# Zero-fill of the expert slot buffer moved from the attention stage to the state-space stage of layer 1, issued from the scalar queue with a quarter-width source

A Trainium2 kernel in raw Bass, reviewed for correctness before it was run.

## The reference

~~~python
import math
import jax, jax.numpy as jnp
from jax import lax
import numpy as np
D_MODEL = 1024
BATCH = 1
SEQ = 128
DEPTH = 2
DEC_BATCH = 1
DEC_SEQ = 512
PAST_LEN = 128
GRID_W = 64
D_MIX = D_MODEL
SSD_WIDTH = D_MIX // 2
SSD_HEAD_DIM = 64
SSD_HEADS = SSD_WIDTH // SSD_HEAD_DIM
SSD_GROUPS = 2
SSD_STATE = 64
SSD_CONV = 5
SSD_CHUNK = 128
SSD_XBC = SSD_WIDTH + 2 * SSD_GROUPS * SSD_STATE
MLA_WIDTH = D_MIX - SSD_WIDTH
MLA_V_DIM = 64
MLA_HEADS = MLA_WIDTH // MLA_V_DIM
MLA_NOPE_DIM = 64
MLA_ROPE_DIM = 32
MLA_Q_RANK = 384
MLA_KV_RANK = 256
ROPE_THETA = 10000.0
Q_BLOCK = 128
D_FF = 2816
N_EXPERTS = 8
TOP_K = 2
D_FF_EXPERT = 1408
N_DENSE_LAYERS = (DEPTH + 1) // 2
N_MOE_LAYERS = DEPTH // 2
N_MOD = 6
EPS = 1e-6
IN_COLS = SSD_WIDTH + SSD_XBC + 2 * SSD_HEADS + MLA_Q_RANK + MLA_KV_RANK + MLA_ROPE_DIM
kernel_name = "hybrid_ssd_mla_prefix_diffusion_step"
def rms_norm(x, g):
    xf = x.astype(jnp.float32)
    y = xf * lax.rsqrt(jnp.mean(xf * xf, axis=-1, keepdims=True) + EPS)
    return (y * g.astype(jnp.float32)).astype(x.dtype)
def centred_depthwise_conv(u, w, b):
    pad = SSD_CONV // 2
    length = u.shape[1]
    up = jnp.pad(u, ((0, 0), (pad, pad), (0, 0)))
    out = b
    for k in range(SSD_CONV):
        out = out + up[:, k:k + length] * w[k]
    return out
def ssd_chunked(x, dt, a, bm, cm, h0):
    b, length, nh, p = x.shape
    n = bm.shape[-1]
    q = SSD_CHUNK
    nc = length // q
    xc = x.reshape(b, nc, q, nh, p)
    bc = bm.reshape(b, nc, q, nh, n)
    cc = cm.reshape(b, nc, q, nh, n)
    dtc = dt.reshape(b, nc, q, nh)
    la = jnp.cumsum((dtc * a).astype(jnp.float32), axis=2)
    lower = jnp.tril(jnp.ones((q, q), dtype=bool))[:, :, None]
    seg = la[:, :, :, None, :] - la[:, :, None, :, :]
    decay = jnp.exp(jnp.where(lower, seg, -jnp.inf)).astype(x.dtype)
    scores = jnp.einsum('bcthn,bcshn->bctsh', cc, bc) * decay * dtc[:, :, None, :, :]
    y_intra = jnp.einsum('bctsh,bcshp->bcthp', scores, xc)
    to_end = jnp.exp(la[:, :, -1:, :] - la).astype(x.dtype)
    chunk_states = jnp.einsum('bcshn,bcsh,bcshp->bchpn', bc, to_end * dtc, xc)
    chunk_decay = jnp.exp(la[:, :, -1, :]).astype(x.dtype)
    def step(h, inp):
        st, dec = inp
        return h * dec[:, :, None, None] + st, h
    h_final, h_start = lax.scan(step, h0, (jnp.moveaxis(chunk_states, 1, 0), jnp.moveaxis(chunk_decay, 1, 0)))
    h_start = jnp.moveaxis(h_start, 0, 1)
    y_inter = jnp.einsum('bcthn,bchpn->bcthp', cc, h_start) * jnp.exp(la).astype(x.dtype)[..., None]
    return (y_intra + y_inter).reshape(b, length, nh, p), h_final
def axial_rope_tables(n_tokens, dtype):
    rows = n_tokens // GRID_W
    row = jnp.repeat(jnp.arange(rows, dtype=jnp.float32), GRID_W)
    col = jnp.tile(jnp.arange(GRID_W, dtype=jnp.float32), rows)
    half = MLA_ROPE_DIM // 2
    inv = ROPE_THETA ** (-jnp.arange(0, half, 2, dtype=jnp.float32) / half)
    ar = row[:, None] * inv[None, :]
    ac = col[:, None] * inv[None, :]
    ang = jnp.concatenate([ar, ar, ac, ac], axis=-1)
    return jnp.cos(ang).astype(dtype), jnp.sin(ang).astype(dtype)
def apply_axial_rope(u, cos, sin):
    r1, r2, c1, c2 = jnp.split(u, 4, axis=-1)
    rot = jnp.concatenate([-r2, r1, -c2, c1], axis=-1)
    return u * cos + rot * sin
def blocked_attention(q, k, v):
    b, lq, nh, dqk = q.shape
    scale = dqk ** -0.5
    qb = jnp.moveaxis(q.reshape(b, lq // Q_BLOCK, Q_BLOCK, nh, dqk), 1, 0)
    def one_block(qblk):
        s = jnp.einsum('bqhd,bkhd->bhqk', qblk, k).astype(jnp.float32) * scale
        pr = jax.nn.softmax(s, axis=-1).astype(v.dtype)
        return jnp.einsum('bhqk,bkhd->bqhd', pr, v)
    out = lax.map(one_block, qb)
    return jnp.moveaxis(out, 0, 1).reshape(b, lq, nh, v.shape[-1])
def token_mixers(h, w_in, conv_w, conv_b, dt_bias, a_log, d_skip, ssd_norm, q_norm, w_uq, kv_norm, w_ukv,
                 mla_norm, w_out, ctx):
    b, length, _ = h.shape
    proj = h @ w_in
    s1 = SSD_WIDTH
    s2 = s1 + SSD_XBC
    s3 = s2 + 2 * SSD_HEADS
    s4 = s3 + MLA_Q_RANK
    s5 = s4 + MLA_KV_RANK
    z, xbc, dt_raw, cq, ckv, k_rope = jnp.split(proj, [s1, s2, s3, s4, s5], axis=-1)
    xbc = jax.nn.silu(centred_depthwise_conv(xbc, conv_w, conv_b))
    xs, bm, cm = jnp.split(xbc, [SSD_WIDTH, SSD_WIDTH + SSD_GROUPS * SSD_STATE], axis=-1)
    xs = xs.reshape(b, length, SSD_HEADS, SSD_HEAD_DIM)
    rep = SSD_HEADS // SSD_GROUPS
    bm = jnp.repeat(bm.reshape(b, length, SSD_GROUPS, SSD_STATE), rep, axis=2)
    cm = jnp.repeat(cm.reshape(b, length, SSD_GROUPS, SSD_STATE), rep, axis=2)
    dt = jax.nn.softplus(dt_raw.reshape(b, length, 2, SSD_HEADS) + dt_bias)
    a = -jnp.exp(a_log.astype(jnp.float32))
    if ctx is None:
        h0 = jnp.zeros((b, 2, SSD_HEADS, SSD_HEAD_DIM, SSD_STATE), h.dtype)
    else:
        h0 = ctx[2]
    y_f, h_f = ssd_chunked(xs, dt[:, :, 0], a[0], bm, cm, h0[:, 0])
    flip = lambda u: jnp.flip(u, axis=1)
    y_b, h_b = ssd_chunked(flip(xs), flip(dt[:, :, 1]), a[1], flip(bm), flip(cm), h0[:, 1])
    y_ssd = y_f + flip(y_b) + d_skip[:, None] * xs
    y_ssd = y_ssd * jax.nn.silu(z.reshape(b, length, SSD_HEADS, SSD_HEAD_DIM))
    y_ssd = rms_norm(y_ssd.reshape(b, length, SSD_WIDTH), ssd_norm)
    q = (rms_norm(cq, q_norm) @ w_uq).reshape(b, length, MLA_HEADS, MLA_NOPE_DIM + MLA_ROPE_DIM)
    q_nope, q_rope = jnp.split(q, [MLA_NOPE_DIM], axis=-1)
    ckv_n = rms_norm(ckv, kv_norm)
    if ctx is None:
        ckv_all, kr_all = ckv_n, k_rope
    else:
        cos, sin = axial_rope_tables(length, h.dtype)
        q_rope = apply_axial_rope(q_rope, cos[:, None, :], sin[:, None, :])
        kr_lat = apply_axial_rope(k_rope, cos, sin)
        ckv_all = jnp.concatenate([ctx[0], ckv_n], axis=1)
        kr_all = jnp.concatenate([ctx[1], kr_lat], axis=1)
    n_keys = ckv_all.shape[1]
    kv = (ckv_all @ w_ukv).reshape(b, n_keys, MLA_HEADS, MLA_NOPE_DIM + MLA_V_DIM)
    k_nope, v = jnp.split(kv, [MLA_NOPE_DIM], axis=-1)
    k_full = jnp.concatenate(
        [k_nope, jnp.broadcast_to(kr_all[:, :, None, :], (b, n_keys, MLA_HEADS, MLA_ROPE_DIM))], axis=-1)
    q_full = jnp.concatenate([q_nope, q_rope], axis=-1)
    o = blocked_attention(q_full, k_full, v).reshape(b, length, MLA_WIDTH)
    o = rms_norm(o, mla_norm)
    y = jnp.concatenate([y_ssd, o], axis=-1) @ w_out
    if ctx is None:
        return y, (ckv_n, k_rope, jnp.stack([h_f, h_b], axis=1))
    return y, None
def swiglu(u, w_gate, w_up, w_down):
    return (jax.nn.silu(u @ w_gate) * (u @ w_up)) @ w_down
def moe_swiglu(u, router, w_gate, w_up, w_down):
    logits = (u @ router).astype(jnp.float32)
    top_v, top_i = lax.top_k(logits, TOP_K)
    top_w = jax.nn.softmax(top_v, axis=-1)
    combine = jnp.sum(jax.nn.one_hot(top_i, N_EXPERTS, dtype=jnp.float32) * top_w[..., None], axis=-2)
    hidden = jax.nn.silu(jnp.einsum('bld,edf->blef', u, w_gate)) * jnp.einsum('bld,edf->blef', u, w_up)
    hidden = hidden * combine.astype(u.dtype)[..., None]
    return jnp.einsum('blef,efd->bld', hidden, w_down)
def trunk_layer(x, mod, norms, mix_params, ffn, ctx):
    shift1, scale1, gate1, shift2, scale2, gate2 = jnp.split(mod, N_MOD, axis=-1)
    g_pre1, g_post1, g_pre2, g_post2 = norms
    h = rms_norm(x, g_pre1) * (1 + scale1) + shift1
    y, ctx_out = token_mixers(h, *mix_params, ctx=ctx)
    x = x + gate1 * rms_norm(y, g_post1)
    h = rms_norm(x, g_pre2) * (1 + scale2) + shift2
    x = x + gate2 * rms_norm(ffn(h), g_post2)
    return x, ctx_out
def setup_inputs(seed: int = 0) -> dict:
    key = jax.random.key(seed)
    ks = jax.random.split(key, 48)
    cnt = [0]
    def nk():
        cnt[0] += 1
        return ks[cnt[0]]
    def nrm(shape, scale=1.0):
        return jax.random.normal(nk(), shape, jnp.float32) * scale
    def gain(shape):
        return 1.0 + nrm(shape, 0.05)
    dt0 = jnp.exp(jax.random.uniform(nk(), (DEPTH, 2, SSD_HEADS), jnp.float32,
                                     minval=math.log(1e-3), maxval=math.log(1e-1)))
    dt_bias = dt0 + jnp.log(-jnp.expm1(-dt0))
    a_log = jnp.log(jax.random.uniform(nk(), (DEPTH, 2, SSD_HEADS), jnp.float32, minval=1.0, maxval=16.0))
    return {
        "x_prompt": nrm((BATCH, SEQ, D_MODEL)),
        "x_sample": nrm((DEC_BATCH, DEC_SEQ, D_MODEL)),
        "cache_ckv": nrm((DEC_BATCH, DEPTH, PAST_LEN, MLA_KV_RANK)),
        "cache_krope": nrm((DEC_BATCH, DEPTH, PAST_LEN, MLA_ROPE_DIM)),
        "state_ssm": nrm((DEC_BATCH, DEPTH, 2, SSD_HEADS, SSD_HEAD_DIM, SSD_STATE), 0.5),
        "c": nrm((DEC_BATCH, D_MODEL)),
        "c_ctx": nrm((D_MODEL,)),
        "w_mod": nrm((DEPTH, D_MODEL, N_MOD * D_MODEL), 0.5 * D_MODEL ** -0.5),
        "b_mod": nrm((DEPTH, N_MOD * D_MODEL), 0.02),
        "norm_pre_mix": gain((DEPTH, D_MODEL)),
        "norm_post_mix": gain((DEPTH, D_MODEL)),
        "norm_pre_ffn": gain((DEPTH, D_MODEL)),
        "norm_post_ffn": gain((DEPTH, D_MODEL)),
        "w_in": nrm((DEPTH, D_MODEL, IN_COLS), D_MODEL ** -0.5),
        "conv_w": nrm((DEPTH, SSD_CONV, SSD_XBC), SSD_CONV ** -0.5),
        "conv_b": nrm((DEPTH, SSD_XBC), 0.02),
        "dt_bias": dt_bias,
        "a_log": a_log,
        "d_skip": gain((DEPTH, SSD_HEADS)),
        "ssd_norm": gain((DEPTH, SSD_WIDTH)),
        "q_norm": gain((DEPTH, MLA_Q_RANK)),
        "w_uq": nrm((DEPTH, MLA_Q_RANK, MLA_HEADS * (MLA_NOPE_DIM + MLA_ROPE_DIM)), MLA_Q_RANK ** -0.5),
        "kv_norm": gain((DEPTH, MLA_KV_RANK)),
        "w_ukv": nrm((DEPTH, MLA_KV_RANK, MLA_HEADS * (MLA_NOPE_DIM + MLA_V_DIM)), MLA_KV_RANK ** -0.5),
        "mla_norm": gain((DEPTH, MLA_WIDTH)),
        "w_out": nrm((DEPTH, D_MIX, D_MODEL), D_MIX ** -0.5),
        "ffn_w_gate": nrm((N_DENSE_LAYERS, D_MODEL, D_FF), D_MODEL ** -0.5),
        "ffn_w_up": nrm((N_DENSE_LAYERS, D_MODEL, D_FF), D_MODEL ** -0.5),
        "ffn_w_down": nrm((N_DENSE_LAYERS, D_FF, D_MODEL), D_FF ** -0.5),
        "moe_router": nrm((N_MOE_LAYERS, D_MODEL, N_EXPERTS), D_MODEL ** -0.5),
        "moe_w_gate": nrm((N_MOE_LAYERS, N_EXPERTS, D_MODEL, D_FF_EXPERT), D_MODEL ** -0.5),
        "moe_w_up": nrm((N_MOE_LAYERS, N_EXPERTS, D_MODEL, D_FF_EXPERT), D_MODEL ** -0.5),
        "moe_w_down": nrm((N_MOE_LAYERS, N_EXPERTS, D_FF_EXPERT, D_MODEL), D_FF_EXPERT ** -0.5),
    }
def reference(x_prompt, x_sample, cache_ckv, cache_krope, state_ssm, c, c_ctx, w_mod, b_mod,
              norm_pre_mix, norm_post_mix, norm_pre_ffn, norm_post_ffn, w_in, conv_w, conv_b, dt_bias, a_log,
              d_skip, ssd_norm, q_norm, w_uq, kv_norm, w_ukv, mla_norm, w_out, ffn_w_gate, ffn_w_up, ffn_w_down,
              moe_router, moe_w_gate, moe_w_up, moe_w_down):
    xp = x_prompt
    xs = x_sample
    silu_c = jax.nn.silu(c)
    silu_ctx = jax.nn.silu(c_ctx)
    new_ckv, new_kr, new_ssm = [], [], []
    for i in range(DEPTH):
        norms = (norm_pre_mix[i], norm_post_mix[i], norm_pre_ffn[i], norm_post_ffn[i])
        mix_params = (w_in[i], conv_w[i], conv_b[i], dt_bias[i], a_log[i], d_skip[i], ssd_norm[i], q_norm[i],
                      w_uq[i], kv_norm[i], w_ukv[i], mla_norm[i], w_out[i])
        j = i // 2
        if i % 2 == 0:
            ffn = lambda u, j=j: swiglu(u, ffn_w_gate[j], ffn_w_up[j], ffn_w_down[j])
        else:
            ffn = lambda u, j=j: moe_swiglu(u, moe_router[j], moe_w_gate[j], moe_w_up[j], moe_w_down[j])
        mod_ctx = (silu_ctx @ w_mod[i] + b_mod[i])[None, None, :]
        xp, (ckv_i, kr_i, ssm_i) = trunk_layer(xp, mod_ctx, norms, mix_params, ffn, None)
        new_ckv.append(ckv_i)
        new_kr.append(kr_i)
        new_ssm.append(ssm_i)
        mod_lat = (silu_c @ w_mod[i] + b_mod[i])[:, None, :]
        xs, _ = trunk_layer(xs, mod_lat, norms, mix_params, ffn,
                            (cache_ckv[:, i], cache_krope[:, i], state_ssm[:, i]))
    return (xp, xs, jnp.stack(new_ckv, axis=1), jnp.stack(new_kr, axis=1), jnp.stack(new_ssm, axis=1))
_drawn_inputs = setup_inputs
def setup_inputs(seed=0):
    import zlib
    import numpy as np
    out = dict(_drawn_inputs(seed))
    spreads = {}
    factors = {'d_skip': 2.792, 'q_norm': 3.516}
    for name, (base, spread) in spreads.items():
        noise = np.random.default_rng([zlib.crc32(name.encode()), seed]).standard_normal(out[name].shape)
        drawn = base * np.exp(spread * noise) if base else spread * noise
        out[name] = __import__('jax').numpy.asarray(drawn.astype(out[name].dtype))
    for name, factor in factors.items():
        out[name] = (out[name] * factor).astype(out[name].dtype)
    return out
~~~

## The kernel before

This version passed the check below.

Parts that the change does not touch are left out, as marked.

~~~python
from contextlib import ExitStack
import concourse.bass as bass
from concourse import mybir
F32 = mybir.dt.float32
F32R = mybir.dt.float32r
U32 = mybir.dt.uint32
ALU = mybir.AluOpType
ACT = mybir.ActivationFunctionType
AX_X = mybir.AxisListType.X
P = 128
D = 1024
KD = D // P
LAT = 512
CTX = 128
T = LAT + CTX
TB = T // P
LB = LAT // P
HT = T // 2
SEQ_OF = [0] * LB + [1]
SSDW, NH, HD, NG, NS = 512, 8, 64, 2, 64
XBC = SSDW + 2 * NG * NS
XF = XBC // P
TAPS = 5
PADW = 2 + LAT + 2 + 2 + CTX + 2
QR, KVR, ROPE, NOPE, VD = 384, 256, 32, 64, 64
QD = NOPE + ROPE
PAST = 128
KEYS = PAST + T
KB = KEYS // P
C_DT = SSDW + XBC
C_CQ = C_DT + 2 * NH
C_KV = C_CQ + QR
C_KR = C_KV + KVR
IN_COLS = C_KR + ROPE
NMOD = 6
FE = 1408
FT = FE // P
NE = 8
EPS = 1e-6
SCALE = float(QD) ** -0.5
FAR = -1e30
class Signal:
    def __init__(self, nc, ctx, name):
        self.sem = ctx.enter_context(nc.semaphore(name))
# ... lines 45 to 51 left out
    def close(self):
        self.base, self.sent = self.base + self.sent, 0
def insert_dim(ap, at, n):
    dims = [list(d) for d in ap.ap]
    dims.insert(at, [0, n])
    return bass.AP(tensor=ap.tensor, offset=ap.offset, ap=dims)
class Program:
    def __init__(self, nc, io, ctx):
# ... lines 60 to 65 left out
        self.psum = ctx.enter_context(nc.psum_tensor("psum", [P, 8, 512], F32))
# ... lines 67 to 80 left out
    def sb(self, name, shape, dt=F32, ctx=None):
        return (ctx or self.ctx).enter_context(self.nc.sbuf_tensor(name, shape, dt))
# ... lines 83 to 130 left out
UNIT = 512
UNITS = NMOD * D // UNIT
QUARTERS = 4
QK = KD // QUARTERS
MM_STEPS = 2
UNIT_STEPS = MM_STEPS + 1
# ... lines 137 to 210 left out
def stage_first_modulation(p):
# ... lines 212 to 247 left out
    p.close_stage()
def stage_pre_norm(p, l, which, hT, split=None, weights=None, clear=None):
    nc = p.nc
    sq, mean, root, xn, tr, ev, far_ev, far_hi, far_lo = (p.sig(n) for n in (
# ... lines 252 to 254 left out
    with ExitStack() as own:
# ... lines 256 to 258 left out
        with nc.Block() as block:
# ... lines 260 to 312 left out
            def _(dve):
                link = chained(dve_c)
                def scaled(b):
                    dve.tensor_scalar(xs[:, b % 2], p.x[:, b], p.rstd[:, b:b + 1], None, ALU.mult).then_inc(*xn.up())
                dve.wait_ge(*sq.at(TB))
                dve.tensor_scalar(p.stat[:], p.stat[:], 1.0 / D, EPS, ALU.mult, ALU.add).then_inc(*mean.up())
# ... lines 319 to 340 left out
class InWeights:
    PIECES = [(SSDW + f * P, SSDW + (f + 2) * P) for f in range(0, XF, 2)] + \
             [(C_DT, (C_DT + IN_COLS) // 2), ((C_DT + IN_COLS) // 2, IN_COLS), (0, SSDW // 2), (SSDW // 2, SSDW)]
    WIDEST = max(hi - lo for lo, hi in PIECES)
# ... lines 345 to 373 left out
def stage_in_proj(p, l, w, h_hi, h_lo, t):
# ... lines 375 to 381 left out
    groups = [(i, 2 * i + f, half) for i in range(feature_pieces) for f in range(2) for half in range(2)] + \
             [(i, b, None) for i in pieces[feature_pieces:] for b in range(TB)]
    with ExitStack() as own:
        cw, cb = p.sb(f"conv_taps{l}", [P, XF, TAPS], ctx=own), p.sb(f"conv_bias{l}", [P, XF], ctx=own)
# ... lines 386 to 388 left out
        with nc.Block() as block:
            @block.sync
            def _(sp):
# ... lines 392 to 395 left out
                for i in pieces[2:]:
                    w.load(sp, i)
            @block.gpsimd
            def _(pool):
                pool.memset(pad[:, :, 0:2], 0.0)
# ... lines 401 to 419 left out
            def _(pe):
                for g, (i, j, half) in enumerate(groups):
# ... lines 422 to 425 left out
                    for k in range(KD):
                        for n, (mw, mh) in enumerate(((hi, h_hi), (hi, h_lo), (lo, h_hi))):
                            first, final = k == 0 and n == 0, k == KD - 1 and n == 2
                            if half is None:
                                width = w.PIECES[i][1] - w.PIECES[i][0]
                                last = pe.matmul(p.psum[:, g % 8, 0:width], mh[:, k, j * P:(j + 1) * P],
                                                 mw[:, k, :], start=first, stop=final)
                            else:
                                last = pe.matmul(p.psum[:, g % 8, 0:HT], mw[:, k, (j % 2) * P:(j % 2 + 1) * P],
                                                 mh[:, k, half * HT:(half + 1) * HT], start=first, stop=final)
                    last.then_inc(*mm.up())
            @block.vector
            def _(dve):
# ... lines 439 to 441 left out
                for g, (i, j, half) in enumerate(groups):
                    dve.wait_ge(*mm.at(g + 1))
                    if half is None:
                        lo, hi = w.PIECES[i]
                        for c0, c1, tile in homes:
# ... lines 447 to 454 left out
                    dve.tensor_copy(pad[:, j % 2, 2 + HT:2 + LAT], p.psum[:, g % 8, 0:LAT - HT])
                    dve.tensor_copy(pad[:, j % 2, 6 + LAT:6 + LAT + CTX],
                                    p.psum[:, g % 8, LAT - HT:HT]).then_inc(*ev.up())
                    dve.wait_ge(*ev.at(g + 1))
                    width = PADW - 4
                    if j >= 2:
                        dve.wait_ge(*silu_done.at(j - 1))
                    link(dve, dve.tensor_scalar(acc[:, j % 2], pad[:, j % 2, 0:width], cw[:, j, 0:1], None, ALU.mult))
                    for k in range(1, TAPS):
                        ins = dve.scalar_tensor_tensor(out=acc[:, j % 2], in0=pad[:, j % 2, k:k + width],
                                                       scalar=cw[:, j, k:k + 1], in1=acc[:, j % 2],
                                                       op0=ALU.mult, op1=ALU.add)
                        if k < TAPS - 1:
                            link(dve, ins)
                    ins.then_inc(*conv_done.up())
    for signal in p.stream_signals:
        signal.close()
    p.close_stage()
def stage_ssd(p, l, t):
    nc, io = p.nc, p.io
    small = p.sig("ssd_small")
    dve_c = p.sig("dve_chain")
    dt_pre, e_neg, ln_u, a_exp, z_silu = (p.sig(n) for n in ("dt_pre", "dt_exp", "dt_log", "a_exp", "z_silu"))
    da_ready, la_ps, la_sb, la_exps = p.sig("da_ready"), p.sig("la_ps"), p.sig("la_sb"), p.sig("la_exps")
    turned, turned_out = p.sig("xs_turned"), p.sig("xs_turned_out")
    wx_ready, cs_ps, cs_used = p.sig("wx_ready"), p.sig("cs_ps"), p.sig("cs_used")
    st_in, st_turned, st_ready = p.sig("st_in"), p.sig("st_turned"), p.sig("st_ready")
    lab_ps, seg_ready, dec_ready, cb_ps, s_ready, y_ps, y_used = (p.sig(n) for n in (
        "lab_ps", "seg_ready", "decay_ready", "cb_ps", "scores_ready", "y_ps", "y_used"))
    squares = p.sig("pn_squares")
    cb_kept, parts_ready = p.sig("cb_kept"), p.sig("silu_parts_ready")
    fin_turned, fin_out, fin_stored = p.sig("fin_turned"), p.sig("fin_out"), p.sig("fin_stored")
    with ExitStack() as own:
        def sb(name, shape):
            return p.sb(f"ssd_{name}{l}", shape, ctx=own)
        dtb, alog, dsk = sb("dtb", [P, 2 * NH]), sb("alog", [P, 2 * NH]), sb("dsk", [P, NH])
        btok = sb("btok", [P, TB, P])
        s5 = [P, TB, 2 * NH]
        v, neg, e, u, ln, dt, da, la, el, te, cd = (sb(n, s5) for n in (
            "v", "neg", "e", "u", "ln", "dt", "da", "la", "el", "te", "cd"))
        cdg = sb("cdg", [P, TB, 2, NH // 2])
        wx = sb("wx", [P, 2, 2, SSDW])
        hs = sb("hs", [P, 2, TB, 256])
        stl = sb("stl", [P, 2, 2, P])
        hfin = sb("hfin", [P, 2, 256])
        junk, junk2 = sb("junk", [P, QR]), sb("junk2", [P, KVR])
        seg = sb("seg", [P, 2, NH, P])
        cbs = sb("cbs", [P, NG, P])
        t1, t2 = sb("t1", [P, SSDW]), sb("t2", [P, SSDW])
        xbc, z, xst, y = t["xbc"], t["z"], t["xst"], t["y_ssd"]
        dtr = t["dtcq"][:, :, 0:2 * NH]
        mod = Modulation(p, modulation_units(l)[0], 7, own, f"ssd{l}", 8)
        def unit_steps(n):
            return range(UNIT_STEPS * n, UNIT_STEPS * (n + 1)) if n < len(mod.units) else ()
        with nc.Block() as block:
            @block.sync
            def _(sp):
                for tile, name in ((dtb, "dt_bias"), (alog, "a_log"), (dsk, "d_skip")):
                    row = io[name][l].rearrange("a b -> (a b)") if name != "d_skip" else io[name][l]
                    sp.dma_start(tile[:], row.partition_broadcast(P)).then_inc(*small.up(16))
                for d in range(2):
                    for g in range(2):
                        sp.dma_start(stl[:, d, :, g * NS:(g + 1) * NS], io["state_ssm"][0, l, d, 4 * g:4 * g + 4].rearrange(
                            "(j h) q n -> (h q) j n", h=2)).then_inc(*st_in.up(16))
                mod.load(sp)
                sp.wait_ge(*fin_out.at(2))
                for d in range(2):
                    for g in range(2):
                        sp.dma_start(io["new_ssm"][0, l, d, 4 * g:4 * g + 4].rearrange("(j h) q n -> (h q) j n", h=2),
                                     stl[:, d, :, g * NS:(g + 1) * NS]).then_inc(*fin_stored.up(16))
                sp.wait_ge(*fin_stored.at(64))
            @block.scalar
            def _(act):
                act.wait_ge(*small.at(48))
                act.wait_ge(*dt_pre.at(1))
                act.activation(e[:], neg[:], ACT.Exp).then_inc(*e_neg.up())
                act.activation(alog[:], alog[:], ACT.Exp).then_inc(*a_exp.up())
                act.wait_ge(*dt_pre.at(2))
                act.activation(ln[:], u[:], ACT.Ln).then_inc(*ln_u.up())
                act.wait_ge(*la_sb.at(1))
                act.activation(el[:], la[:], ACT.Exp)
                act.activation(cd[:], cd[:], ACT.Exp)
                act.activation(te[:], te[:], ACT.Exp).then_inc(*la_exps.up())
                act.activation(z[:], z[:], ACT.Silu).then_inc(*z_silu.up())
                for b in range(TB):
                    for d in range(2):
                        act.wait_ge(*seg_ready.at(2 * b + d + 1))
                        act.activation(seg[:, d], seg[:, d], ACT.Exp).then_inc(*dec_ready.up())
                    if b >= 1:
                        act.wait_ge(*squares.at(2 * b))
                    act.activation(junk[:], t["dtcq"][:, b, 2 * NH:], ACT.Square,
                                   accum_out=t["stat"][:, 0, b:b + 1]).then_inc(*squares.up())
# ... lines 547 to 626 left out
            def _(dve):
                link = chained(dve_c)
                pad_conditioning(p, link, dve, parts_ready)
                dve.wait_ge(*small.at(48))
                link(dve, dve.tensor_tensor(v[:], dtr, insert_dim(dtb[:], 1, TB), ALU.add))
                dve.scalar_tensor_tensor(out=neg[:], in0=v[:], scalar=-1.0, in1=v[:], op0=ALU.mult,
                                         op1=ALU.min).then_inc(*dt_pre.up())
                dve.wait_ge(*e_neg.at(1))
                link(dve, dve.tensor_scalar(u[:], e[:], 1.0, None, ALU.add))
                link(dve, dve.tensor_scalar(dt[:], u[:], -1.0, None, ALU.add))
                link(dve, dve.tensor_tensor(dt[:], e[:], dt[:], ALU.subtract))
                dve.scalar_tensor_tensor(out=v[:], in0=v[:], scalar=0.0, in1=dt[:], op0=ALU.max,
# ... lines 639 to 642 left out
                dve.wait_ge(*a_exp.at(1))
                dve.scalar_tensor_tensor(out=da[:], in0=dt[:], scalar=-1.0, in1=insert_dim(alog[:], 1, TB),
                                         op0=ALU.mult, op1=ALU.mult).then_inc(*da_ready.up())
                dve.wait_ge(*st_turned.at(1))
# ... lines 647 to 695 left out
                for b in range(TB):
# ... lines 697 to 710 left out
                    for h in range(NH):
                        last = dve.tensor_scalar(seg[:, 0, h], seg[:, 0, h], dt[:, b, h:h + 1], None, ALU.mult)
                    link(dve, last)
                    dve.wait_ge(*dec_ready.at(2 * b + 2))
# ... lines 715 to 720 left out
                    for g in range(NG):
                        last = dve.tensor_tensor(seg[:, 0, 4 * g:4 * g + 4], seg[:, 0, 4 * g:4 * g + 4],
                                                 insert_dim(cbs[:, g], 1, 4), ALU.mult)
                    last.then_inc(*s_ready.up())
                    for step in unit_steps(2 + b)[0:MM_STEPS]:
# ... lines 726 to 734 left out
                        return la_exp.to_broadcast([P, NG, NH // NG, HD])
                    dve.wait_ge(*y_ps.at(b + 1))
                    link(dve, dve.tensor_tensor(by_group(t1[:]), inter(0), heads_la(0), ALU.mult))
                    link(dve, dve.tensor_tensor(by_group(t2[:]), inter(1), heads_la(1), ALU.mult))
                    link(dve, dve.tensor_tensor(t1[:], t1[:], t2[:], ALU.add))
                    link(dve, dve.tensor_tensor(heads(t2[:]), heads(xst[:, b]), dsk[:].to_broadcast([P, NH, HD]),
                                                ALU.mult))
                    link(dve, dve.tensor_tensor(t2[:], p.psum[:, 4], t2[:], ALU.add))
                    link(dve, dve.tensor_tensor(t1[:], t1[:], t2[:], ALU.add))
                    if b == 0:
                        dve.wait_ge(*z_silu.at(1))
                    dve.tensor_tensor(y[:, b], t1[:], z[:, b], ALU.mult).then_inc(*y_used.up())
                    for step in unit_steps(2 + b)[MM_STEPS:]:
                        mod.on_vector(dve, step)
                dve.wait_ge(*fin_turned.at(1))
                dve.tensor_copy(stl[:, 0], p.psum[:, 4, 0:256].rearrange("p (j c) -> p j c", j=2)).then_inc(*fin_out.up())
                dve.tensor_copy(stl[:, 1], p.psum[:, 4, 256:512].rearrange("p (j c) -> p j c", j=2)).then_inc(*fin_out.up())
    p.close_stage()
def stage_attention(p, l, t, slots=None):
    nc, io = p.nc, p.io
    w_in, gains_in, cache_in = p.sig("at_w_in"), p.sig("at_gains_in"), p.sig("at_cache_in")
    mean, root, rs = p.sig("at_mean"), p.sig("at_root"), p.sig("at_rstd")
    kvn, krt_ready, lat_tr, lat_ev = p.sig("at_kvn"), p.sig("at_krt"), p.sig("at_lat_turned"), p.sig("at_lat_out")
    new_out = p.sig("at_new_stored")
    gm_ps, gm_ev, qt_ready = p.sig("at_gemm_ps"), p.sig("at_gemm_out"), p.sig("at_q_ready")
    tr_ps, tr_ev = p.sig("at_turned"), p.sig("at_turned_out")
    sc_ps, mx_ready, e_ready, pt_ps, pt_ev, o_ps, o_ev = (p.sig(n) for n in (
        "at_scores_ps", "at_max", "at_exp", "at_probs_turned", "at_probs_out", "at_o_ps", "at_o_out"))
    zeroed = p.sig("at_zeroed")
    dve_c = p.sig("dve_chain")
    QF, VF = QR // P, KVR // P
    with ExitStack() as own:
        def sb(name, shape):
            return p.sb(f"at_{name}{l}", shape, ctx=own)
        wq = sb("wq", [P, QF, NH * QD])
        wkv = sb("wkv", [P, VF, NH * (NOPE + VD)])
        gq, kvrow = sb("gq", [P, QF]), sb("kvrow", [P, KVR])
        cos, sin = sb("cos", [P, LB, ROPE]), sb("sin", [P, LB, ROPE])
        past = sb("past", [P, KVR])
        krt = sb("krt", [P, KB, QD])
        stat, rstd = t["stat"], sb("rstd", [P, 2, TB])
        cqT = sb("cqT", [P, QF, T])
        ckvT = sb("ckvT", [P, VF, KEYS])
        qtok = sb("qtok", [P, 2, NH * QD])
        ra, rb = sb("ra", [P, NH, ROPE]), sb("rb", [P, NH, ROPE])
        qT = sb("qT", [P, NH, T])
        kT = t["qkv_room"].rearrange("p (h k) -> p h k", h=NH)
        vt = sb("vt", [P, KB, NH * VD])
        prob = sb("prob", [P, 2, LAT + PAST])
        probT = sb("probT", [P, 2, LAT + PAST])
        mx = sb("mx", [P, 2 * NH, 2])
        total = sb("total", [P, 2, NH])
        zeros = sb("zeros", [P, D]) if slots else None
        cq, ckr, o = t["dtcq"][:, :, 2 * NH:], t["ckr"], t["o"]
        ck, kr = ckr[:, :, 0:KVR], ckr[:, :, KVR:KVR + ROPE]
        mod = Modulation(p, modulation_units(l)[1], 7, own, f"at{l}", 6)
        turns = [("past", 0)] + [("tok", b) for b in range(TB)]
        items = [(b, h) for b in range(TB) for h in range(NH)]
        step_at = {s * 5 // 2: s for s in range(len(mod.steps))}
        def keys_of(b):
            return (0, PAST + LAT) if b < LB else (PAST + LAT, KEYS)
        with nc.Block() as block:
            @block.sync
            def _(sp):
                with nc.allow_non_contiguous_dma(reason="one gain per partition"):
                    sp.dma_start(gq[:], io["q_norm"][l].rearrange("(k p) -> p k", p=P)).then_inc(*gains_in.up(16))
                sp.dma_start(kvrow[:], io["kv_norm"][l].partition_broadcast(P)).then_inc(*gains_in.up(16))
                sp.dma_start(cos[:], io["rope_cos"].rearrange("(b p) r -> p b r", p=P)).then_inc(*gains_in.up(16))
                sp.dma_start(sin[:], io["rope_sin"].rearrange("(b p) r -> p b r", p=P)).then_inc(*gains_in.up(16))
                sp.dma_start(past[:], io["cache_ckv"][0, l]).then_inc(*cache_in.up(16))
                sp.wait_ge(*zeroed.at(1))
                sp.dma_start(krt[:, 0, NOPE:QD], io["cache_krope"][0, l]).then_inc(*cache_in.up(16))
                sp.dma_start(wq[:], io["w_uq"][l].rearrange("(k p) f -> p k f", p=P)).then_inc(*w_in.up(16))
                sp.dma_start(wkv[:], io["w_ukv"][l].rearrange("(k p) f -> p k f", p=P)).then_inc(*w_in.up(16))
                sp.dma_start(io["new_krope"][0, l], kr[:, LB]).then_inc(*new_out.up(16))
                sp.wait_ge(*kvn.at(TB))
                sp.dma_start(io["new_ckv"][0, l], ck[:, LB]).then_inc(*new_out.up(16))
                mod.load(sp)
                if slots:
                    sp.wait_ge(*zeroed.at(2))
                    for i in range(1, MAX_BLOCKS + 2):
                        sp.dma_start(slots["slots"][i * SL:(i + 1) * SL], zeros[:]).then_inc(slots["cleared"], 16)
                sp.wait_ge(*new_out.at(32))
            @block.gpsimd
            def _(pool):
                pool.memset(krt[:], 0.0).then_inc(*zeroed.up())
                if slots:
                    pool.memset(zeros[:], 0.0).then_inc(*zeroed.up())
            @block.scalar
            def _(act):
                act.wait_ge(*mean.at(1))
                act.activation(rstd[:], stat[:], ACT.Sqrt).then_inc(*root.up())
                for n, (b, h) in enumerate(items):
                    lo, hi = keys_of(b)
                    act.wait_ge(*mx_ready.at(n + 1))
                    if n >= 2:
                        act.wait_ge(*pt_ps.at(n - 1))
                    if b >= 2 and h == 0:
                        act.wait_ge(*o_ev.at(b - 1))
                    w = (hi - lo) // 2
                    act.activation(prob[:, n % 2, 0:hi - lo].rearrange("p (a k) -> p a k", a=2),
                                   p.psum[:, 2 * (n % 2):2 * (n % 2) + 2, 0:w], ACT.Exp,
                                   bias=mx[:, n % (2 * NH), 1:2], scale=SCALE,
                                   accum_out=total[:, b % 2, h:h + 1]).then_inc(*e_ready.up())
            @block.tensor
            def _(pe):
# ... lines 841 to 849 left out
                for n, (kind, b) in enumerate(turns):
# ... lines 851 to 854 left out
                    for k in range(VF):
                        src = past[:, k * P:(k + 1) * P] if kind == "past" else ck[:, b, k * P:(k + 1) * P]
                        last = pe.transpose(p.psum[:, 2 * (n % 4), k * P:(k + 1) * P], src, p.ident[:])
                    if kind == "tok":
# ... lines 859 to 876 left out
                for h in range(NH):
                    if h < 2:
                        pe.wait_ge(*gm_ev.at(TB - 1 + h))
                    else:
                        pe.wait_ge(*gm_ev.at(TB + h - 1))
                    for part in range(2):
# ... lines 883 to 945 left out
            def _(dve):
                link = chained(dve_c)
                def rotate(u, b, n):
                    def quarters(ap):
                        return ap.rearrange("p n (a s r) -> p (n a) s r", a=2, s=2) if n == 1 else \
                            ap.rearrange("p n (a s r) -> p n a s r", a=2, s=2)
                    c, s = insert_dim(cos[:, b], 1, n), insert_dim(sin[:, b], 1, n)
                    link(dve, dve.tensor_tensor(ra[:, 0:n], u, c, ALU.mult))
                    for side in range(2):
# ... lines 955 to 966 left out
                for b in range(TB):
                    dve.scalar_tensor_tensor(out=ck[:, b], in0=ck[:, b], scalar=rstd[:, 1, b:b + 1], in1=kvrow[:],
                                             op0=ALU.mult, op1=ALU.mult)
                    dve.tensor_scalar(cq[:, b], cq[:, b], rstd[:, 0, b:b + 1], None, ALU.mult).then_inc(*kvn.up())
                dve.wait_ge(*zeroed.at(1))
                for b in range(LB):
                    link(dve, dve.tensor_copy(krt[:, 1 + b, NOPE:QD], kr[:, b]))
# ... lines 974 to 1018 left out
                def largest(n):
# ... lines 1020 to 1024 left out
                    link(dve, dve.tensor_reduce(m[:, 0:1], p.psum[:, 2 * (n % 2):2 * (n % 2) + 2, 0:w],
                                                mybir.AxisListType.XY, ALU.max))
                    dve.tensor_scalar(m[:, 1:2], m[:, 0:1], -SCALE, None, ALU.mult).then_inc(*mx_ready.up())
                def take_block(b):
                    dve.wait_ge(*o_ps.at(NH * (b + 1)))
# ... lines 1030 to 1204 left out
SL = P
MAX_BLOCKS = (2 * T - NE) // SL + NE
SLOT_ROWS = (MAX_BLOCKS + 2) * SL
def stage_router(p, l, hT, r):
# ... lines 1209 to 1216 left out
    with ExitStack() as own:
# ... lines 1218 to 1233 left out
        with nc.Block() as block:
# ... lines 1235 to 1241 left out
            def _(pool):
# ... lines 1243 to 1248 left out
                pool.wait_ge(*turned_dve.at(TB))
                pool.wait_ge(r["cleared"], 16 * (MAX_BLOCKS + 1))
                for j in range(2):
                    for b in range(TB):
                        pool.indirect_dma_start(
                            out=r["slots"], out_offset=bass.IndirectOffsetOnAxis(ap=r["slot"][:, j, b:b + 1], axis=0),
                            in_=ht[:, b], in_offset=None).then_inc(r["dispatched"], 16)
            @block.tensor
            def _(pe):
# ... lines 1258 to 1333 left out
G_PIECES = 2 * FT
PIECES = G_PIECES + KD
SLOT = [i % 4 for i in range(G_PIECES)] + [2, 3, 0, 1, 2, 3, 2, 3]
PAIR = [i % 4 for i in range(G_PIECES)] + [2, 3, 0, 1, 2, 3, 2, 3]
# ... lines 1338 to 1341 left out
GW = 256
GROUPS = [(c, min(c + GW, FE), D // (2 * (min(c + GW, FE) - c))) for c in range(0, FE, GW)]
NGR = len(GROUPS)
GROUP_PIECES = [(g, j) for g, (_, _, deep) in enumerate(GROUPS) for j in range(KD // deep)]
GROUP_LAST = [max(i for i, (of, _) in enumerate(GROUP_PIECES) if of == g) for g in range(NGR)]
GU = len(GROUP_PIECES)
EXPERT_PIECES = GU + FT
RING = 5
WHOLE_F = 3
SPLIT_F = FT - WHOLE_F
SPLIT = GU + SPLIT_F
SPLIT_GROUPS = SPLIT_F * P // GW
LANDINGS = [(0, 1), (1, 2), (2, 4), (4, 8), (8, 12), (12, 16), (16, 20), (20, 22), (22, 26), (26, SPLIT), (SPLIT, EXPERT_PIECES)]
LANDING_OF = [n for n, (lo, hi) in enumerate(LANDINGS) for _ in range(lo, hi)]
def stage_sparse_experts(p, l, r):
    nc, io = p.nc, p.io
    sem = p.sig
    N, WG = EXPERT_PIECES, NGR - SPLIT_GROUPS
# ... lines 1360 to 1367 left out
    with ExitStack() as own:
# ... lines 1369 to 1390 left out
        with nc.Block() as block:
            @block.sync
            def _(sp):
                sp.wait_ge(r["dispatched"], 16 * 2 * TB)
                sp.wait_ge(*zeroed.at(len(credit) + 1))
                n = n_blocks(sp)
                with sp.Fori(0, MAX_BLOCKS) as b:
                    with sp.If(b < n):
                        e = sp.value_load(r["table"][0:1, bass.ds(b, 1)], min_val=0, max_val=NE - 1)
                        fresh = sp.value_load(r["table"][0:1, bass.ds(b + MAX_BLOCKS, 1)], min_val=0, max_val=1)
                        sp.wait_ge(*x_turned.at(b + 1))
                        sp.dma_start(xg[:], slot_rows((b + 1) * SL)).then_inc(*x_in.up(16))
                        for i in range(N):
                            if i < SPLIT:
# ... lines 1405 to 1408 left out
                sp.wait_ge(*x_turned.at(n + 1))
                sp.dma_start(xg[:], slot_rows((n + 1) * SL)).then_inc(*x_in.up(16))
            @block.scalar
            def _(act):
# ... lines 1413 to 1416 left out
                def take_outputs():
                    for half in range(2):
                        act.activation(ysb[:, half * 512:(half + 1) * 512], p.psum[:, half], ACT.Copy).then_inc(*y_out.up(1))
                act.wait_ge(*zeroed.at(len(credit) + 1))
                act.dma_start(r["slots"][0:SL], ysb[:]).then_inc(*y_stored.up(16))
                n = n_blocks(act)
                act.wait_ge(*x_turned.at(2))
                take_tokens()
                with act.Fori(0, MAX_BLOCKS) as b:
                    with act.If(b < n):
# ... lines 1427 to 1440 left out
                        for i in range(SPLIT):
                            lo, hi = LANDINGS[LANDING_OF[i]]
                            act.wait_ge(*raw_in[LANDING_OF[i]].at(16 * (hi - lo) * (b + 1)))
                            act.wait_ge(*piece_done.at(b * N + (SPLIT + i - RING + 1 if i < RING else N + i - RING + 1)))
                            act.activation(wh[:, i % RING], raw_of(i), ACT.Copy).then_inc(*hi_done.up(1))
                            if i == RING - 1:
# ... lines 1447 to 1449 left out
                                act.wait_ge(*y_out.at(2 * (b + 1)))
                                act.dma_start(slot_rows(b * SL), ysb[:]).then_inc(*y_stored.up(16))
                            if i >= 7 and (i - 7) % 4 == 0 and (i - 7) // 4 < NGR - 1:
                                gate((i - 7) // 4)
# ... lines 1454 to 1464 left out
                act.wait_ge(*y_out.at(2 * (n + 1)))
                act.dma_start(slot_rows(n * SL), ysb[:]).then_inc(r["y_last"], 16)
            @block.tensor
            def _(pe):
# ... lines 1469 to 1473 left out
                n = n_blocks(pe)
                pe.wait_ge(*zeroed.at(len(credit) + 1))
                pe.wait_ge(*x_in.at(16))
                turn_tokens()
# ... lines 1478 to 1532 left out
            def _(dve):
# ... lines 1534 to 1540 left out
                for j, (signal, count) in enumerate(credit.items()):
                    dve.memset(spare[:, j:j + 1], 0.0).then_inc(*signal.up(count))
                dve.memset(ysb[:], 0.0).then_inc(*zeroed.up(1))
                dve.engine_nop().then_inc(*zeroed.up(len(credit)))
                n = n_blocks(dve)
                take_tokens(0)
# ... lines 1547 to 1636 left out
def stage_dense(p, l, hi, lo, acc):
    nc, io = p.nc, p.io
    halves_ff = 2
    sem = lambda name: p.ctx.enter_context(nc.semaphore(f"{name}{l}"))
# ... lines 1641 to 1644 left out
    with ExitStack() as own:
# ... lines 1646 to 1659 left out
        with nc.Block() as block:
# ... lines 1661 to 1668 left out
            def _(act):
                with act.Fori(0, halves_ff) as e:
                    for i in range(PIECES):
# ... lines 1672 to 1675 left out
                        if i % 2 == 1 and 0 <= f < FT:
                            act.wait_ge(piece_done, (e + 1) * PIECES + 2 * f + 1)
                            act.wait_ge(taken, (e + 1) * PIECES + 2 * f)
                            act.activation(sg[:].rearrange("p (a c) -> p a c", a=2),
                                           p.psum[:, 2 * PAIR[2 * f]:2 * PAIR[2 * f] + 2, 0:HT],
                                           ACT.Silu).then_inc(gate_act, 1)
            @block.gpsimd
            def _(pool):
                with pool.Fori(0, halves_ff) as e:
# ... lines 1685 to 1690 left out
            def _(pe):
                pe.wait_ge(zeroed, 1)
                with pe.Fori(0, halves_ff) as e:
                    for i in range(PIECES):
                        pe.wait_ge(lo_done, (e + 1) * PIECES + i + 1)
                        pe.wait_ge(taken, (e + 1) * PIECES + last_user(PAIR, i) + 1)
                        if i == G_PIECES:
                            pe.wait_ge(hid_ready, (e + 1) * FT)
                        steps = KD if i < G_PIECES else FT
                        mh, ml = (hi, lo) if i < G_PIECES else (hh, hl)
                        for k in range(steps):
                            cols = slice(k * P, (k + 1) * P)
# ... lines 1703 to 1709 left out
            def _(dve):
                dve.memset(sg[:, 0:1], 0.0).then_inc(lo_done, PIECES)
                dve.memset(sg[:, 1:2], 0.0).then_inc(piece_done, PIECES)
                dve.memset(sg[:, 2:3], 0.0).then_inc(taken, PIECES)
                dve.engine_nop().then_inc(zeroed, 1)
                with dve.Fori(0, halves_ff) as e:
                    links = 0
# ... lines 1717 to 1721 left out
                    for i in range(PIECES):
# ... lines 1723 to 1726 left out
                        if i < G_PIECES:
# ... lines 1728 to 1735 left out
                            dve.engine_nop().then_inc(taken, 2)
                        else:
                            m = acc[:, i - G_PIECES].rearrange("p (a c) -> p a c", a=2)
                            dve.tensor_tensor(m, m, halves, ALU.add).then_inc(taken, 1)
    p.close_stage()
def stage_ffn_out(p, l, acc, token_major):
# ... lines 1742 to 1745 left out
    with ExitStack() as own:
# ... lines 1747 to 1754 left out
        with nc.Block() as block:
# ... lines 1756 to 1767 left out
            def _(pe):
                gate_rows(p, pe, l, 1, gr_ps, gr_ev)
                for b in range(0 if token_major else TB):
                    if b >= 2:
                        pe.wait_ge(*res.at(b - 1))
# ... lines 1773 to 1785 left out
def build(nc, io):
    with ExitStack() as ctx:
        p = Program(nc, io, ctx)
        slot_dram = nc.dram_tensor("slots", (SLOT_ROWS, D), F32, kind="Internal").ap()
        slots = {"slots": slot_dram}
        for name in ("cleared", "dispatched", "y_last"):
            slots[name] = ctx.enter_context(nc.semaphore(f"slots_{name}"))
        stage_setup(p)
        stage_first_modulation(p)
        for l in range(2):
            with ExitStack() as mixer:
                def sb(name, shape, where=mixer):
                    return p.sb(f"mx_{name}{l}", shape, ctx=where)
                t = {"z": sb("z", [P, TB, SSDW]), "dtcq": sb("dtcq", [P, TB, 2 * NH + QR]),
                     "ckr": sb("ckr", [P, TB, KVR + ROPE]),
                     "xst": sb("xst", [P, TB, SSDW]), "stat": sb("stat", [P, 2, TB]), "qkv_room": sb("qkv_room", [P, NH * KEYS])}
                t["y_ssd"] = t["z"]
                t["o"] = t["xst"]
                p.silu_wide = p.sb(f"silu_wide{l}", [P, KD, 32], ctx=mixer)
                scan = mixer.enter_context(ExitStack())
                t["xbc"] = sb("xbc", [P, XF, T], scan)
                with ExitStack() as inner:
                    hi = p.sb(f"hm_hi{l}", [P, KD, T], F32R, ctx=inner)
                    lo = p.sb(f"hm_lo{l}", [P, KD, T], F32R, ctx=inner)
                    weights = InWeights(p, l, t["qkv_room"], inner)
                    stage_pre_norm(p, l, 0, None, (hi, lo), weights)
                    stage_in_proj(p, l, weights, hi, lo, t)
                stage_ssd(p, l, t)
                scan.close()
                stage_attention(p, l, t, slots if l == 1 else None)
                stage_out_proj(p, l, t)
            if l == 1:
                for prefix in ("at_", "win_", "conv_", "ssd_"):
                    p.retire(prefix)
            with ExitStack() as ffn:
                if l % 2 == 0:
                    acc = p.sb(f"acc{l}", [P, KD, T], ctx=ffn)
                    with ExitStack() as inner:
                        hi = p.sb(f"h_hi{l}", [P, KD, T], F32R, ctx=inner)
                        lo = p.sb(f"h_lo{l}", [P, KD, T], F32R, ctx=inner)
                        stage_pre_norm(p, l, 1, None, (hi, lo), clear=acc[:])
                        stage_dense(p, l, hi, lo, acc)
                    stage_ffn_out(p, l, acc, token_major=False)
                else:
                    r = {"kept_x": nc.dram_tensor("kept_x", (T, D), F32, kind="Internal").ap(),
                         "slot": p.sb("slot", [P, 2, TB], U32, ctx=ffn),
                         "share": p.sb("share", [P, 2, TB], ctx=ffn),
                         "table": p.sb("table", [1, 2 * MAX_BLOCKS + 2], I32, ctx=ffn),
                         **slots}
                    with ExitStack() as norm:
                        hT = p.sb(f"hTf{l}", [P, KD, T], ctx=norm)
# ... lines 1837 to 1841 left out
def rope_tables():
# ... lines 1843 to 1845 left out
    col = np.tile(np.arange(64, dtype=np.float32), rows)
    half = ROPE // 2
    inv = (np.float32(10000.0) ** (-np.arange(0, half, 2, dtype=np.float32) / half)).astype(np.float32)
    ar, ac = row[:, None] * inv[None, :], col[:, None] * inv[None, :]
    ang = np.concatenate([ar, ar, ac, ac], axis=-1).astype(np.float32)
    sign = np.repeat(np.array([-1, 1, -1, 1], np.float32), half // 2)
# ... lines 1852 to 1861 left out
_OUTS = {"y_prompt": (1, CTX, D), "y_sample": (1, LAT, D), "new_ckv": (1, 2, CTX, KVR),
         "new_krope": (1, 2, CTX, ROPE), "new_ssm": (1, 2, 2, NH, HD, NS)}
def kernel(**inputs):
# ... lines 1865 to 1872 left out
    for name, a in arrays.items():
        io[name] = nc.dram_tensor(name, a.shape, mybir.dt.from_np(a.dtype), kind="ExternalInput").ap()
    for name, shape in _OUTS.items():
        io[name] = nc.dram_tensor(f"out_{name}", shape, F32, kind="ExternalOutput").ap()
# ... lines 1877 to 1880 left out
~~~

## The change

The DRAM slot buffer for the sparse experts must be zeroed before the router scatters tokens into it. The change issues those stores at the start of the layer 1 state-space stage instead of late in attention, so that they overlap with compute and leave attention's sync queue alone. The source shrinks from a full-width tile to a 256-column tile that each store reads four times through a step-0 dimension. The stage ends only when all the stores have landed.

~~~diff
--- before.py
+++ after.py
@@ -469,9 +469,9 @@
                     ins.then_inc(*conv_done.up())
     for signal in p.stream_signals:
         signal.close()
     p.close_stage()
-def stage_ssd(p, l, t):
+def stage_ssd(p, l, t, slots=None):
     nc, io = p.nc, p.io
     small = p.sig("ssd_small")
     dve_c = p.sig("dve_chain")
     dt_pre, e_neg, ln_u, a_exp, z_silu = (p.sig(n) for n in ("dt_pre", "dt_exp", "dt_log", "a_exp", "z_silu"))
@@ -503,8 +503,9 @@
         t1, t2 = sb("t1", [P, SSDW]), sb("t2", [P, SSDW])
         xbc, z, xst, y = t["xbc"], t["z"], t["xst"], t["y_ssd"]
         dtr = t["dtcq"][:, :, 0:2 * NH]
         mod = Modulation(p, modulation_units(l)[0], 7, own, f"ssd{l}", 8)
+        zeros, zeros_ready = sb("zeros", [P, D // 4]), p.sig("ssd_zeros")
         def unit_steps(n):
             return range(UNIT_STEPS * n, UNIT_STEPS * (n + 1)) if n < len(mod.units) else ()
         with nc.Block() as block:
             @block.sync
@@ -522,10 +523,21 @@
                     for g in range(2):
                         sp.dma_start(io["new_ssm"][0, l, d, 4 * g:4 * g + 4].rearrange("(j h) q n -> (h q) j n", h=2),
                                      stl[:, d, :, g * NS:(g + 1) * NS]).then_inc(*fin_stored.up(16))
                 sp.wait_ge(*fin_stored.at(64))
+                if slots:
+                    sp.wait_ge(slots["cleared"], 16 * (MAX_BLOCKS + 1))
+            if slots:
+                @block.gpsimd
+                def _(pool):
+                    pool.memset(zeros[:], 0.0).then_inc(*zeros_ready.up())
             @block.scalar
             def _(act):
+                if slots:
+                    act.wait_ge(*zeros_ready.at(1))
+                    for i in range(1, MAX_BLOCKS + 2):
+                        act.dma_start(slots["slots"][i * SL:(i + 1) * SL].rearrange("p (q c) -> p q c", q=4),
+                                      insert_dim(zeros[:], 1, 4)).then_inc(slots["cleared"], 16)
                 act.wait_ge(*small.at(48))
                 act.wait_ge(*dt_pre.at(1))
                 act.activation(e[:], neg[:], ACT.Exp).then_inc(*e_neg.up())
                 act.activation(alog[:], alog[:], ACT.Exp).then_inc(*a_exp.up())
@@ -749,9 +761,9 @@
                 dve.wait_ge(*fin_turned.at(1))
                 dve.tensor_copy(stl[:, 0], p.psum[:, 4, 0:256].rearrange("p (j c) -> p j c", j=2)).then_inc(*fin_out.up())
                 dve.tensor_copy(stl[:, 1], p.psum[:, 4, 256:512].rearrange("p (j c) -> p j c", j=2)).then_inc(*fin_out.up())
     p.close_stage()
-def stage_attention(p, l, t, slots=None):
+def stage_attention(p, l, t):
     nc, io = p.nc, p.io
     w_in, gains_in, cache_in = p.sig("at_w_in"), p.sig("at_gains_in"), p.sig("at_cache_in")
     mean, root, rs = p.sig("at_mean"), p.sig("at_root"), p.sig("at_rstd")
     kvn, krt_ready, lat_tr, lat_ev = p.sig("at_kvn"), p.sig("at_krt"), p.sig("at_lat_turned"), p.sig("at_lat_out")
@@ -783,9 +795,8 @@
         prob = sb("prob", [P, 2, LAT + PAST])
         probT = sb("probT", [P, 2, LAT + PAST])
         mx = sb("mx", [P, 2 * NH, 2])
         total = sb("total", [P, 2, NH])
-        zeros = sb("zeros", [P, D]) if slots else None
         cq, ckr, o = t["dtcq"][:, :, 2 * NH:], t["ckr"], t["o"]
         ck, kr = ckr[:, :, 0:KVR], ckr[:, :, KVR:KVR + ROPE]
         mod = Modulation(p, modulation_units(l)[1], 7, own, f"at{l}", 6)
         turns = [("past", 0)] + [("tok", b) for b in range(TB)]
@@ -809,18 +820,12 @@
                 sp.dma_start(io["new_krope"][0, l], kr[:, LB]).then_inc(*new_out.up(16))
                 sp.wait_ge(*kvn.at(TB))
                 sp.dma_start(io["new_ckv"][0, l], ck[:, LB]).then_inc(*new_out.up(16))
                 mod.load(sp)
-                if slots:
-                    sp.wait_ge(*zeroed.at(2))
-                    for i in range(1, MAX_BLOCKS + 2):
-                        sp.dma_start(slots["slots"][i * SL:(i + 1) * SL], zeros[:]).then_inc(slots["cleared"], 16)
                 sp.wait_ge(*new_out.at(32))
             @block.gpsimd
             def _(pool):
                 pool.memset(krt[:], 0.0).then_inc(*zeroed.up())
-                if slots:
-                    pool.memset(zeros[:], 0.0).then_inc(*zeroed.up())
             @block.scalar
             def _(act):
                 act.wait_ge(*mean.at(1))
                 act.activation(rstd[:], stat[:], ACT.Sqrt).then_inc(*root.up())
@@ -1809,11 +1814,11 @@
                     lo = p.sb(f"hm_lo{l}", [P, KD, T], F32R, ctx=inner)
                     weights = InWeights(p, l, t["qkv_room"], inner)
                     stage_pre_norm(p, l, 0, None, (hi, lo), weights)
                     stage_in_proj(p, l, weights, hi, lo, t)
-                stage_ssd(p, l, t)
+                stage_ssd(p, l, t, slots if l == 1 else None)
                 scan.close()
-                stage_attention(p, l, t, slots if l == 1 else None)
+                stage_attention(p, l, t)
                 stage_out_proj(p, l, t)
             if l == 1:
                 for prefix in ("at_", "win_", "conv_", "ssd_"):
                     p.retire(prefix)
~~~

## The check

The check is the build for the chip, then a run in the instruction-level simulator with its race detector on. The run must end, and the outputs must be finite and agree with the reference within bounds. The ways it can end:

A. it passes
B. a data race: two accesses to the same memory (SBUF, PSUM or DRAM) that nothing orders, a PSUM bank conflict among them
C. a semaphore race: a wait that different increments can meet, or an increment or clear that is not ordered with a wait and can change what the wait sees
D. deadlock or hang: instructions wait on each other for ever, whether the build finds the cycle, the simulator stops, or the run times out
E. NaN or inf turns up in an output or on the way
F. wrong values: finite, but they differ from the reference by more than the check allows
G. a read of memory that was never written or still holds another tile's data, or an access out of bounds
H. the build refuses the kernel: no space, an operand or instruction that the hardware rules do not allow, or a check of the builder such as low-precision accumulation
I. the chip stops the program with an error

## The review, before the run

**Source tile `zeros`.** The only writer is `pool.memset(zeros[:], 0.0).then_inc(*zeros_ready.up())`. The only readers are the scalar-queue stores, behind `act.wait_ge(*zeros_ready.at(1))`. In layer 0 nothing increments the signal, so its base is still 0 in layer 1. There one increment meets one wait.

**Reuse of `zeros` while stores are in flight.** The tile belongs to `own`, so attention takes its bytes next. The new `sp.wait_ge(slots["cleared"], 16 * (MAX_BLOCKS + 1))` holds SP inside the block until every store has finished. The `new_ssm` stores already rely on the same form, `sp.wait_ge(*fin_stored.at(64))`. The old attention code had no such wait, so the new order is stricter.

**Counts on `cleared`.** `MAX_BLOCKS` is (1280 − 8)//128 + 8 = 17. `range(1, MAX_BLOCKS + 2)` gives 18 stores of 16, so the total is 288. SP in this stage and Pool in the router both wait for 288, which is every increment there is. No partial completion can meet either wait. The old stores on SP are removed, and the call passes `slots` only at `l == 1`, so nothing is counted twice.

**DRAM order.** The stores cover rows 128 to 2431, and `SLOT_ROWS` is 19·128 = 2432. The 18 ranges are disjoint. The router's scatter still waits on `r["cleared"]`. Rows 0 to 127 are still written by the experts stage.

**Access pattern.** The destination is [128, 4, 256] over 1024 columns. `insert_dim(zeros[:], 1, 4)` gives [row,128],[0,4],[1,256], the same shape. The partition stays in dim 0, the last dim is contiguous in 1 KiB runs, and both sides are F32. The Trainium skill (DMA: Bandwidth & Descriptors) allows a source to repeat elements; only a repeated destination is a hazard. That is about 32 data descriptors per engine per store, far below 65,535. A builder that dislikes a step-0 middle dim on an SBUF source is the remaining doubt.

**SBUF space.** Per partition, the visible SSD tiles take about 44.8 KB and the mixer tiles with `xbc` about 75.2 KB. Attention before the change held about 59.9 KB of mixer tiles plus 92.1 KB of its own, with the 4 KB zero tile. Without `Modulation`, SSD is about 121 KB with the new 1 KB, against 152 KB for an attention stage that built. If the 8 against 6 in `Modulation` is a ring depth, two more pieces of 4 KB (`QK` × `UNIT` fp32) do not close a gap of about 31 KB. SSD stays the smaller stage.

**Deadlock.** Pool waits on nothing before its memset. ACT waits on Pool only, then issues the stores and goes on. SP waits on ACT's stores at its very end, and nothing in this block needs SP after that point. `dt_pre`, `small` and the later ACT waits keep their order.

**Attention after removal.** `zeroed` now gets one increment per layer. The visible waits use `zeroed.at(1)`, and the `at(2)` wait is gone with its code. `at()` is relative to the stage base, so layer 1 still matches.

**Semaphores.** One new signal, `ssd_zeros`, is created. Its prefix is in the list given to `p.retire`, so it is released before the router and experts stages with the others. At the earlier peak one more should fit.

**Engine block.** The `@block.gpsimd` body is new in this stage. The omitted lines run from the end of the scalar body to the vector body, and a second Pool body there would be a problem. The visible signals and code show no Pool work.

**Numerics.** All four quarters of each row receive 0.0, so values are unchanged.

The least trusted place is the step-0 SBUF source in `act.dma_start`, with the omitted lines of the stage next.

Chances: A 0.90, B 0.02, C 0.015, D 0.01, E 0.005, F 0.01, G 0.01, H 0.025, I 0.005.

Forecast: A

## The result

The version passed the check. It also gave the right result on a Trainium2 chip.

## An earlier try

An earlier version of this change failed with a data race:

~~~text
RaceCondition: Single-core race (core 0)
WRITE(wmod_at1) without proper synchronization with prior op READ(ssd_zeros1) that updates slots_cleared to 288, but this WRITE only waited on slots_cleared >= 0. Both are SDMA packets (numbered per (queue, engine) ring, over the whole run, in the order their producers registered them): prior is packets on HWDGE queue of Activation (qActDynamicHW) engines 0,1,2,3,4,5,6,7,8,9,10,11,12,13,14,15 (#29 on engine 0); current is packets on HWDGE queue of SP (qSPDynamicHW) engines 0,1,2,3,4,5,6,7,8,9,10,11,12,13,14,15 (#229 on engine 0): different DMA queues, and nothing but a waited semaphore orders  [cut]
Prior Instruction I-9120 : ACT DMACopy out=[dt.float32@slots_set+2359296:[[256, 512], [1, 1], [1, 256]]] in=[dt.float32@ssd_zeros1_set:[[256, 128], [0, 4], [1, 256]]] queue=qActDynamicHW mode=Copy oob_is_err=True cce_op=AluOpType.bypass single_packet=False ant_dge_precooked=False  update:S[slots_cleared]+=16
[cut]
~~~

From that version to this one:

~~~diff
--- before.py
+++ after.py
@@ -518,18 +518,20 @@
                         sp.dma_start(stl[:, d, :, g * NS:(g + 1) * NS], io["state_ssm"][0, l, d, 4 * g:4 * g + 4].rearrange(
                             "(j h) q n -> (h q) j n", h=2)).then_inc(*st_in.up(16))
                 mod.load(sp)
                 sp.wait_ge(*fin_out.at(2))
                 for d in range(2):
                     for g in range(2):
                         sp.dma_start(io["new_ssm"][0, l, d, 4 * g:4 * g + 4].rearrange("(j h) q n -> (h q) j n", h=2),
                                      stl[:, d, :, g * NS:(g + 1) * NS]).then_inc(*fin_stored.up(16))
                 sp.wait_ge(*fin_stored.at(64))
+                if slots:
+                    sp.wait_ge(slots["cleared"], 16 * (MAX_BLOCKS + 1))
             if slots:
                 @block.gpsimd
                 def _(pool):
                     pool.memset(zeros[:], 0.0).then_inc(*zeros_ready.up())
             @block.scalar
             def _(act):
                 if slots:
                     act.wait_ge(*zeros_ready.at(1))
                     for i in range(1, MAX_BLOCKS + 2):
~~~

## Which parts matter

Each of these was run through the same check:

- the change without its part at lines 526 to 753 (from `@block.scalar`) of the kernel before: deadlocked ("DeadlockException: Deadlock detected! / simulate(): machine quiescent with 5 timeline(s) still parked — deadlock: /   core 0 I-12445: parked on SemWait { wait: SyncWait { sync_type: semaphore, id: 104, ant_name: Some("slots_cleared"), wait_mode: sem_ge_imm, wait_value: Some(288), wait_reg: None }, receive_overhead_ns: 8 }")

## Why

**The source tile after the stage.** `zeros` lives in `own`, so its bytes are free for attention's tiles once the stage ends, while ACT only issues the stores and moves on.

The earlier try shows that this reuse happens. Without the SP wait, the race detector paired the READ of `ssd_zeros1` that brings `slots_cleared` to 288 with a later WRITE of `wmod_at1`. The READ is on ACT's DMA queue and the WRITE is on SP's, and the WRITE had "only waited on slots_cleared >= 0".

The cure is `sp.wait_ge(slots["cleared"], 16 * (MAX_BLOCKS + 1))` at the end of SP's body. `wmod_at1` is loaded from SP's own queue in the next stage, by `mod.load(sp)`. SP cannot issue that load before it passes the wait, so program order on SP plus the full count orders the pair. That wait and its guard are the whole difference between the two versions, and it decides the result.

**The count.** `MAX_BLOCKS` is 1272 // 128 + 8 = 17, so `range(1, MAX_BLOCKS + 2)` gives 18 stores and 18 · 16 = 288. The tool's 288 agrees. Its output offset of 2359296 = 2304 · 1024 is the row start of the store with `i` = 18, the last one.

A wait for `16 * MAX_BLOCKS` = 272 could let SP go while part of some store was still reading (not run). The Trainium skill (DMA: Bandwidth & Descriptors) says an intermediate semaphore value does not tell which bytes have landed.

**The single producer.** One run left out the part at lines 526 to 753, which holds ACT's stores. It ended with a wait for `slots_cleared` >= 288 parked for ever.

In code order, the lines shown hold two such waits: SP's at the end of `stage_ssd`, then Pool's `pool.wait_ge(r["cleared"], 16 * (MAX_BLOCKS + 1))` in `stage_router`. The only increments shown are ACT's stores, which precede both in the running program; attention's old ones are gone. With ACT's loop missing, neither wait can be met.

The message does not name the engine of I-12445. If SP's new wait was still in that run, SP parked first; if it went with the part, Pool did. The number lies well above the I-9120 of ACT's last store in the earlier try, which points to Pool's later wait if numbers follow code order, but the evidence shown does not settle which. Either way, with attention's stores gone, the waits needed ACT's new ones.

**The first use of the source.** Pool's memset increments `zeros_ready`, and ACT passes `act.wait_ge(*zeros_ready.at(1))` before the first store. Without that line the stores could read bytes not yet zeroed (not run).

**The scatter.** Pool's wait in the router for all 288 still stands between the zero stores and `indirect_dma_start`. A scatter ahead of a zero store would lose token rows (not run).

**The operand.** The earlier try's message prints the source as `[[256, 128], [0, 4], [1, 256]]`. So the builder took the step-0 middle dimension, and the kernel reached the simulator with it. The destination printed as `[[256, 512], [1, 1], [1, 256]]` is the same 128 × 1024 block. Four reads of 256 zeros fill each row.

**Not settled.** The body of `close_stage` is left out, and how engines other than SP are kept off these bytes is not traced here. Nor is there any timing to show that the move made the kernel faster.

## On a chip

The chip run gave the right result, but one right run cannot rule out an in-flight overwrite, which depends on timing; here the order rests on the code's wait for the full 288. Whether the move saves time is open: the Trainium skill (DMA: Bandwidth & Descriptors) says that ACT and SP issue to the same 16 DMA engines, and no timing is shown.

## The review in hindsight

The forecast of A was right, and the step that decided it was the paragraph on reuse of `zeros` while stores are in flight. It saw that the tile belongs to `own`, that attention takes its bytes next, and that SP's wait on `cleared` covers every store. The earlier try shows this to be the real hazard.

That paragraph stopped at a general statement that SP is held "inside the block". The stronger step was available: attention's `mod.load(sp)` is issued by SP itself, so SP's program order after that wait protects that write, whatever the end of the block does.

The review gave its least trust to the step-0 source in `act.dma_start`. The earlier try's message shows that the builder accepted it, so that doubt came to nothing. The count of 18 stores and 288 was worked out correctly, and the tool's figure agrees.

## What to carry to other kernels

When asynchronous stores move to an earlier stage, check two things again: who waits for them before the source tile's bytes are reused, and whether the waits still have a producer. A consumer's wait on the destination does not by itself protect the source: here the router's wait was in place, and the stores still raced with a load in the very next stage. Check that every later write to those bytes, from whichever engine or queue, is ordered after the stores' reads; here the wait for the full count does that for SP's own load of `wmod_at1`.
